# MLA attention scores computed straight from the fp32 queries and keys, with one uniform software-pipeline lag for both attention groups

A Trainium2 kernel in raw Bass, reviewed for correctness before it was run.

## The reference

~~~python
import jax, jax.numpy as jnp
from jax import lax
import numpy as np
D_MODEL = 1024
BATCH = 1
SEQ = 512
DEPTH = 2
N_META = 16
BLOCK = 128
WINDOW = 128
ROPE_THETA = 10000.0
EPS = 1e-6
NEG = -1e30
SWA_HEADS = 8
SWA_KV_HEADS = 2
SWA_HEAD_DIM = 64
SWA_GROUP = SWA_HEADS // SWA_KV_HEADS
MLA_HEADS = 8
MLA_Q_RANK = 256
MLA_KV_RANK = 128
MLA_NOPE_DIM = 64
MLA_ROPE_DIM = 32
MLA_V_DIM = 64
MLA_QK_DIM = MLA_NOPE_DIM + MLA_ROPE_DIM
SWA_Q_W = SWA_HEADS * SWA_HEAD_DIM
SWA_KV_W = SWA_KV_HEADS * SWA_HEAD_DIM
MLA_OUT_W = MLA_HEADS * MLA_V_DIM
MIX_W = SWA_Q_W + MLA_OUT_W
IN_W = SWA_Q_W + 2 * SWA_KV_W + MLA_Q_RANK + MLA_KV_RANK + MLA_ROPE_DIM
D_FF = -(-8 * D_MODEL // (3 * 256)) * 256
kernel_name = "hymba_swa_sink_mla_hybrid"
def rmsnorm(x, g):
    xf = x.astype(jnp.float32)
    y = xf * lax.rsqrt(jnp.mean(xf * xf, axis=-1, keepdims=True) + EPS)
    return (y * g.astype(jnp.float32)).astype(x.dtype)
def rope(x, pos):
    d = x.shape[-1]
    inv = ROPE_THETA ** (-jnp.arange(0, d, 2, dtype=jnp.float32) / d)
    ang = pos[:, None] * inv[None, :]
    cos = jnp.cos(ang)[:, None, :]
    sin = jnp.sin(ang)[:, None, :]
    xf = x.astype(jnp.float32)
    x1, x2 = xf[..., : d // 2], xf[..., d // 2:]
    return jnp.concatenate([x1 * cos - x2 * sin, x2 * cos + x1 * sin], -1).astype(x.dtype)
def swa_sink_attention(q, k, v, sinks, key_valid):
    B, T, _, D = q.shape
    nb = T // BLOCK
    qb = q.reshape(B, nb, BLOCK, SWA_KV_HEADS, SWA_GROUP, D)
    kb = k.reshape(B, nb, BLOCK, SWA_KV_HEADS, D)
    vb = v.reshape(B, nb, BLOCK, SWA_KV_HEADS, D)
    prev = lambda a: jnp.concatenate([jnp.zeros_like(a[:, :1]), a[:, :-1]], axis=1)
    kw = jnp.concatenate([prev(kb), kb], axis=2)
    vw = jnp.concatenate([prev(vb), vb], axis=2)
    s = jnp.einsum("bnqhgd,bnkhd->bhgnqk", qb, kw,
                   preferred_element_type=jnp.float32) * (D ** -0.5)
    qpos = jnp.arange(T).reshape(nb, BLOCK)
    kpos = jnp.concatenate([qpos - BLOCK, qpos], axis=1)
    kv_ok = key_valid.reshape(nb, BLOCK)
    kv_ok = jnp.concatenate(
        [jnp.concatenate([jnp.zeros((1, BLOCK), bool), kv_ok[:-1]], 0), kv_ok], 1)
    diff = qpos[:, :, None] - kpos[:, None, :]
    mask = (diff >= 0) & (diff < WINDOW) & kv_ok[:, None, :]
    s = jnp.where(mask, s, NEG)
    sink = jnp.broadcast_to(
        sinks.astype(jnp.float32).reshape(SWA_KV_HEADS, SWA_GROUP)[None, :, :, None, None, None],
        s.shape[:-1] + (1,))
    p = jax.nn.softmax(jnp.concatenate([s, sink], axis=-1), axis=-1)[..., :-1]
    o = jnp.einsum("bhgnqk,bnkhd->bnqhgd", p.astype(v.dtype), vw)
    return o.reshape(B, T, SWA_HEADS * D)
def causal_block_attention(q, k, v, key_valid):
    B, T, H, dqk = q.shape
    nb = T // BLOCK
    scale = dqk ** -0.5
    qb = jnp.moveaxis(q.reshape(B, nb, BLOCK, H, dqk), 1, 0)
    kpos = jnp.arange(T)
    def one_block(args):
        qblk, i = args
        s = jnp.einsum("bqhd,bkhd->bhqk", qblk, k,
                       preferred_element_type=jnp.float32) * scale
        qpos = i * BLOCK + jnp.arange(BLOCK)
        mask = (kpos[None, :] <= qpos[:, None]) & key_valid[None, :]
        p = jax.nn.softmax(jnp.where(mask, s, NEG), axis=-1)
        return jnp.einsum("bhqk,bkhd->bqhd", p.astype(v.dtype), v)
    o = lax.map(one_block, (qb, jnp.arange(nb)))
    return jnp.moveaxis(o, 0, 1).reshape(B, T, H * v.shape[-1])
def setup_inputs(seed: int = 0) -> dict:
    key = jax.random.key(seed)
    ks = jax.random.split(key, 20)
    f32 = jnp.float32
    nrm = lambda k, shape, scale: jax.random.normal(k, shape, f32) * scale
    gain = lambda k, shape: 1.0 + 0.02 * jax.random.normal(k, shape, f32)
    return {
        "x": nrm(ks[0], (BATCH, SEQ, D_MODEL), 1.0),
        "meta_tokens": nrm(ks[1], (N_META, D_MODEL), 1.0),
        "attn_norm": gain(ks[2], (DEPTH, D_MODEL)),
        "w_in": nrm(ks[3], (DEPTH, D_MODEL, IN_W), D_MODEL ** -0.5),
        "q_norm": gain(ks[4], (DEPTH, MLA_Q_RANK)),
        "w_q_up": nrm(ks[5], (DEPTH, MLA_Q_RANK, MLA_HEADS * MLA_QK_DIM), MLA_Q_RANK ** -0.5),
        "kv_norm": gain(ks[6], (DEPTH, MLA_KV_RANK)),
        "w_kv_up": nrm(ks[7], (DEPTH, MLA_KV_RANK, MLA_HEADS * (MLA_NOPE_DIM + MLA_V_DIM)),
                        MLA_KV_RANK ** -0.5),
        "sinks": nrm(ks[8], (DEPTH, SWA_HEADS), 1.0),
        "out_norm_swa": gain(ks[9], (DEPTH, SWA_Q_W)),
        "out_norm_mla": gain(ks[10], (DEPTH, MLA_OUT_W)),
        "w_o": nrm(ks[11], (DEPTH, MIX_W, D_MODEL), MIX_W ** -0.5),
        "ffn_norm": gain(ks[12], (DEPTH, D_MODEL)),
        "w_gate": nrm(ks[13], (DEPTH, D_MODEL, D_FF), D_MODEL ** -0.5),
        "w_up": nrm(ks[14], (DEPTH, D_MODEL, D_FF), D_MODEL ** -0.5),
        "w_down": nrm(ks[15], (DEPTH, D_FF, D_MODEL), D_FF ** -0.5),
        "final_norm": gain(ks[16], (D_MODEL,)),
    }
def reference(x, meta_tokens, attn_norm, w_in, q_norm, w_q_up, kv_norm, w_kv_up, sinks,
              out_norm_swa, out_norm_mla, w_o, ffn_norm, w_gate, w_up, w_down, final_norm):
    B, S, D = x.shape
    front = (-N_META) % BLOCK
    back = (-S) % BLOCK
    T = front + N_META + S + back
    h = jnp.concatenate([
        jnp.zeros((B, front, D), x.dtype),
        jnp.broadcast_to(meta_tokens.astype(x.dtype)[None], (B, N_META, D)),
        x,
        jnp.zeros((B, back, D), x.dtype)], axis=1)
    idx = jnp.arange(T)
    key_valid = (idx >= front) & (idx < front + N_META + S)
    pos = (idx - front).astype(jnp.float32)
    o1 = SWA_Q_W
    o2 = o1 + SWA_KV_W
    o3 = o2 + SWA_KV_W
    o4 = o3 + MLA_Q_RANK
    o5 = o4 + MLA_KV_RANK
    for l in range(DEPTH):
        u = rmsnorm(h, attn_norm[l])
        proj = u @ w_in[l]
        q_a = rope(proj[..., :o1].reshape(B, T, SWA_HEADS, SWA_HEAD_DIM), pos)
        k_a = rope(proj[..., o1:o2].reshape(B, T, SWA_KV_HEADS, SWA_HEAD_DIM), pos)
        v_a = proj[..., o2:o3].reshape(B, T, SWA_KV_HEADS, SWA_HEAD_DIM)
        out_a = swa_sink_attention(q_a, k_a, v_a, sinks[l], key_valid)
        q_b = (rmsnorm(proj[..., o3:o4], q_norm[l]) @ w_q_up[l]).reshape(
            B, T, MLA_HEADS, MLA_QK_DIM)
        kv_b = (rmsnorm(proj[..., o4:o5], kv_norm[l]) @ w_kv_up[l]).reshape(
            B, T, MLA_HEADS, MLA_NOPE_DIM + MLA_V_DIM)
        k_rope = rope(proj[..., o5:][:, :, None, :], pos)
        q_full = jnp.concatenate(
            [q_b[..., :MLA_NOPE_DIM], rope(q_b[..., MLA_NOPE_DIM:], pos)], axis=-1)
        k_full = jnp.concatenate(
            [kv_b[..., :MLA_NOPE_DIM],
             jnp.broadcast_to(k_rope, (B, T, MLA_HEADS, MLA_ROPE_DIM))], axis=-1)
        v_b = kv_b[..., MLA_NOPE_DIM:]
        out_b = causal_block_attention(q_full, k_full, v_b, key_valid)
        mix = jnp.concatenate([rmsnorm(out_a, out_norm_swa[l]),
                               rmsnorm(out_b, out_norm_mla[l])], axis=-1)
        h = h + mix @ w_o[l]
        u = rmsnorm(h, ffn_norm[l])
        h = h + (jax.nn.silu(u @ w_gate[l]) * (u @ w_up[l])) @ w_down[l]
    h = rmsnorm(h, final_norm)
    start = front + N_META
    return h[:, start:start + S]
_drawn_inputs = setup_inputs
def setup_inputs(seed=0):
    import zlib
    import numpy as np
    out = dict(_drawn_inputs(seed))
    spreads = {}
    factors = {'q_norm': 5.653,
     'kv_norm': 2.779,
     'sinks': 3.827,
     'out_norm_swa': 3.731,
     'out_norm_mla': 3.743,
     'ffn_norm': 4.056,
     'final_norm': 2.84}
    for name, (base, spread) in spreads.items():
        noise = np.random.default_rng([zlib.crc32(name.encode()), seed]).standard_normal(out[name].shape)
        drawn = base * np.exp(spread * noise) if base else spread * noise
        out[name] = __import__('jax').numpy.asarray(drawn.astype(out[name].dtype))
    for name, factor in factors.items():
        out[name] = (out[name] * factor).astype(out[name].dtype)
    return out
~~~

## The kernel before

This version passed the check below.

Parts that the change does not touch are left out, as marked.

~~~python
from contextlib import ExitStack
import numpy as np
import concourse.bass as bass
from concourse import mybir
F32 = mybir.dt.float32
F32R = mybir.dt.float32r
ALU = mybir.AluOpType
ACT = mybir.ActivationFunctionType
AX = mybir.AxisListType
P = 128
D_MODEL = 1024
DEPTH = 2
N_META = 16
SEQ = 512
T = N_META + SEQ
NB = SEQ // P
EPS = 1e-6
NEG = -1e30
HEADS = 8
SWA_DIM = 64
Q_RANK = 256
KV_RANK = 128
NOPE = 64
ROPE = 32
V_DIM = 64
SWA_SCALE = SWA_DIM ** -0.5
MLA_SCALE = (NOPE + ROPE) ** -0.5
D_FF = -(-8 * D_MODEL // (3 * 256)) * 256
KT = D_MODEL // P
FT = D_FF // P
UNIT = KT * P
CHUNK = T // 2
U_IN, U_KV, U_Q, U_O, U_GU, U_DOWN = 0, 10, 11, 13, 21, 21 + 2 * FT
DOWN_PARTS = (6, 6, 5, 5)
DOWN_AT = (0, 6, 12, 17)
UNITS = U_DOWN + KT * len(DOWN_PARTS)
RAW, SPLIT = 4, 2
O_UNITS = [(0, 0), (2, 0), (0, 1), (2, 1), (4, 0), (6, 0), (4, 1), (6, 1)]
S_RING, PT_BANK, O_BANK = 4, 5, 7
S_LONG = 512 - (T - P)
STAT_AT, MIX_AT = 42, 48
META_AT, META_BANK = (1, 21), 4
PROJ = ["kva", "S1", "kr", "qa0", "qa1", "Skv", "KRS", "ka", "Sq", "q0", "q1", "q2", "q3", "va",
        "n0", "n1", "n2", "n3", "VA", "V0", "V1", "VM", "H0", "H1", "H2", "H3", "H4", "H5", "H6", "H7"]
ACT_DRAIN = ["n0", "n1", "n2", "n3"]
DRAIN = ["S1", "kva"] + [name for name in PROJ[2:] if name not in ACT_DRAIN]
UNIT_OF = {"kva": 0, "kr": 1, "qa0": 2, "qa1": 3, "ka": 4, "q0": 5, "q1": 6, "q2": 7, "q3": 8, "va": 9}
A_G = len(PROJ)
A_O = A_G + 2
A_F = A_O + KT
A_D = A_F + 2 * FT + 1
ACCS = A_D + KT
STAT_TILES = [KT, 1, 2, 4, 4, KT]
ST_ATTN, ST_KV, ST_Q, ST_SWA, ST_MLA, ST_FFN = range(6)
STATS = len(STAT_TILES)
C_ID, C_ONES, C_SEL, C_MASK, C_COS, C_SIN, C_TBL = 0, 128, 256, 320, 576, 576 + T, 576 + 2 * T
C_END = 576 + 3 * T
G_ATTN, G_FFN, G_Q, G_KV, G_SWA, G_MLA, G_SINK, G_LAYER = 0, 8, 16, 18, 19, 23, 27, 35
G_FINAL = DEPTH * G_LAYER
G_EPS = G_FINAL + KT
def build(nc, xT, consts, gains, w_in, w_kv, w_q, w_o, w_gate, w_up, w_down, out):
    ctx = ExitStack()
    with ctx:
        base = nc.sbuf_base
        at = [-(-base // 64) * 64]
        def place(name, shape, dt=F32, offset=None):
            size = 4 * int(np.prod(shape[1:]))
            if offset is None:
# ... lines 69 to 71 left out
        def sem(name):
            return ctx.enter_context(nc.semaphore(name))
# ... lines 74 to 82 left out
        x1 = at[0]
        at[0] = x0
        q_swa = place("q_swa", [P, 4, T])
        k_swa = place("k_swa", [P, 2, T])
        v_swa = place("v_swa", [P, NB, P])
        v_swa_meta = place("v_swa_meta", [N_META, P])
        mix_at = at[0]
        q_mla = place("q_mla", [P, HEADS, T])
        k_mla = place("k_mla", [P, HEADS, T])
        q_lo = place("q_lo", [P, HEADS, T], F32R, offset=mix_at)
        k_lo = place("k_lo", [P, HEADS, T], F32R, offset=mix_at + 4 * HEADS * T)
        mix_hi_a = place("mix_hi_a", [P, 4, T], F32R, offset=x0)
        mix_hi_b = place("mix_hi_b", [P, 4, T], F32R, offset=mix_at)
        mix_lo_b = place("mix_lo_b", [P, 4, T], F32R, offset=mix_at + 4 * KT * T)
        v_mla = place("v_mla", [P, NB, HEADS * V_DIM])
        v_mla_meta = place("v_mla_meta", [N_META, HEADS * V_DIM])
        soft_at = at[0]
        probs = place("probs", [P, S_RING, T + 1])
        pT = place("pT", [P, 2, P + NB * P])
        vT_swa = place("vT_swa", [P, T], offset=soft_at)
# ... lines 103 to 129 left out
        neg_max = place("neg_max", [P, S_RING])
        row_sum = place("row_sum", [P, S_RING])
        warm = place("warm", [P, 5 * DEPTH])
        inv_sum = place("inv_sum", [P, S_RING])
        ms = place("ms", [N_META, HEADS, N_META + 1], offset=z)
        mrow = place("mrow", [N_META, 3, HEADS], offset=z + 640)
        mpT = place("mpT", [N_META, HEADS * N_META], offset=z + 768)
        assert at[0] <= nc.sbuf_usable_end, (at[0], nc.sbuf_usable_end)
        kr_t, kr_sum = rot_a, tbl_r[0:64, :]
        q_hi, k_hi = u_hi, u_lo
        first_sq = q_mla
        final = place("final", [P, KT, SEQ], offset=x0)
        ident = cst[:, C_ID:C_ID + P]
        ones = cst[:, C_ONES:C_ONES + P]
        sel = cst[0:64, C_SEL:C_SEL + 64]
        cos_t = cst[:, C_COS:C_COS + T]
        sin_t = cst[:, C_SIN:C_SIN + T]
        tbl = cst[:, C_TBL:C_TBL + T]
        ps = ctx.enter_context(nc.psum_tensor("ps", [P, 8, 512], F32))
# ... lines 149 to 167 left out
        tables_ready = sem("tables_ready")
        latent_ready = sem("latent_ready")
        ch_ready = sem("ch_ready")
        c_ready = sem("c_ready")
        swap_ready = sem("swap_ready")
        rot_step = sem("rot_step")
        krope_ready = sem("krope_ready")
        n_copied = sem("n_copied")
        keys_padded = sem("keys_padded")
        part_hi = sem("part_hi")
        part_lo = sem("part_lo")
        s_ready = sem("s_ready")
        sink_put = sem("sink_put")
        max_ready = sem("max_ready")
        exp_ready = sem("exp_ready")
        inv_ready = sem("inv_ready")
        p_ready = sem("p_ready")
        pT_done = sem("pT_done")
        pT_copied = sem("pT_copied")
        pv_done = sem("pv_done")
# ... lines 188 to 200 left out
        def unit0(L):
            return L * UNITS
        def acc0(L):
            return L * ACCS
        def stat(L, k):
            return L * STATS + k
        def made0(L, k):
            return L * sum(STAT_TILES) + sum(STAT_TILES[:k])
        def added0(L, k):
            return made0(L, k) + stat(L, k)
        def stat_acc(L, k):
# ... lines 212 to 218 left out
        def wait_used(eng, n, it=0):
            L, r = divmod(n, UNITS)
            if r >= U_DOWN:
# ... lines 222 to 224 left out
                else:
                    eng.wait_ge(acc_ready, it + (acc0(L) + A_D + m + 1))
                return
            if r >= U_GU:
# ... lines 229 to 236 left out
            else:
                a = PROJ.index({U_KV: "VM", U_Q: "H3", U_Q + 1: "H7"}.get(r) or
                               next(k for k, u in UNIT_OF.items() if u == r))
            eng.wait_ge(acc_ready, it * 4 + (acc0(L) + a + 1))
        def first(L):
            return 0 if L < DEPTH - 1 else N_META
        def chunks(L):
# ... lines 244 to 260 left out
                for p in range(4):
                    for half in range(2):
                        head = p + 4 * half if g == 0 else 2 * p + half
                        for b in range(NB):
                            yield g, head, b, p, half
        BLOCKS = list(attn_blocks())
        GB = len(BLOCKS) // 2
        def due(i, lag):
            return [x for x in (i - lag - 1, i - lag)
                    if 0 <= x < len(BLOCKS) and i == x + lag + (x < GB)]
        def key_range(g, b):
            diag = N_META + P * b
            if g == 0 and b:
                return diag - P, 2 * P, [b - 1, b], False
            return 0, diag + P, list(range(b + 1)), True
        def s_bank(g, b):
            return b if g == 0 else (4, 0, 1, 3)[b]
        def s_view(g, b, n):
            if g and b == NB - 1:
# ... lines 280 to 297 left out
        def ffn_u(dve, u_part, L, m, f):
            g = L * G_LAYER + G_FFN + m
            dve.wait_ge(drained, acc0(L) + A_O + m + 1)
            u_part(m, gn[:, g:g + 1], f, 2 * KT * L + KT + m)
        block = ctx.enter_context(nc.Block())
        @block.sync
        def _(sp):
            def load(n, src, width=UNIT, it=0):
                slot = n % RAW
                if n >= RAW:
                    sp.wait_ge(lo_ready, it * 4 + (n - RAW + 1))
                sp.dma_start(raw[:, slot, 0:width], src).then_inc(raw_landed[slot], 16)
            for k in range(KT):
                if k == 0:
# ... lines 312 to 333 left out
                with sp.Fori(0, KT) as i:
                    for c, (k0, kn) in enumerate(zip(DOWN_AT, DOWN_PARTS)):
                        load(n0 + U_DOWN + c, w_down[L, i, :, k0 * P:(k0 + kn) * P], kn * P, it=i)
            for m in range(KT):
                sp.wait_ge(final_ready, m + 1)
                sp.dma_start(out[m], final[:, m, :]).then_inc(stored, 16)
            sp.wait_ge(stored, 16 * KT)
        @block.gpsimd
        def _(pool):
            def clear(L, k):
                wait_sum_read(pool, L, k)
                pool.memset(sq_sum[:, :], 0.0).then_inc(sq_added, 1)
            def add(L, k, j):
                f = 0 if k < ST_SWA else first(L)
                pool.wait_ge(sq_made, made0(L, k) + j + 1)
                pool.wait_ge(sq_added, added0(L, k) + j + 1)
                src = first_sq[:, j, :] if L == 0 and k == ST_ATTN else sq[:, :]
                pool.tensor_tensor(sq_sum[:, f:], sq_sum[:, f:], src[:, f:], ALU.add).then_inc(sq_added, 1)
            def sums(L, k):
                clear(L, k)
                for j in range(STAT_TILES[k]):
                    add(L, k, j)
            def attention_parts(L):
                clear(L, ST_SWA)
                pool.wait_ge(sq_added, added0(L, ST_SWA) + 1)
                for i in range(2 * HEADS):
                    whole, hi_, lo_ = ((q_mla, q_hi, q_lo), (k_mla, k_hi, k_lo))[i % 2]
                    pool.wait_ge(part_hi, 2 * HEADS * L + i + 1)
                    if L or i:
                        pool.wait_ge(part_lo, 2 * HEADS * L + i)
                    pool.tensor_tensor(lo_[:, i // 2, :], whole[:, i // 2, :], f32(hi_[:, i // 2, :]),
                                       ALU.subtract).then_inc(part_lo, 1)
                    if i == 11:
                        pool.wait_ge(part_lo, 2 * HEADS * L + i + 1)
                        add(L, ST_SWA, 0)
                        pool.wait_ge(sq_added, added0(L, ST_SWA) + 2)
                pool.wait_ge(part_lo, 2 * HEADS * (L + 1))
                for j in range(1, STAT_TILES[ST_SWA]):
                    add(L, ST_SWA, j)
            def product(f, L, par, step=0):
                pool.wait_ge(silu_done, step + (L * FT + f + 1))
                pool.wait_ge(drained, step * 2 + (acc0(L) + A_F + 2 * f + 3))
                t = first(L)
                pool.tensor_tensor(up[:, par, t:], gate[:, par, t:], up[:, par, t:], ALU.mult)\
                    .then_inc(prod_ready, 1)
            sums(0, ST_ATTN)
            for L in range(DEPTH):
                if L:
                    pool.wait_ge(acc_ready, acc0(L))
                pool.wait_ge(sq_added, added0(L, ST_KV))
                pool.memset(k_swa[64:P, 0, :], 0.0).then_inc(keys_padded, 1)
                pool.wait_ge(keys_padded, 2 * L + 1)
                pool.memset(k_swa[0:64, 1, :], 0.0).then_inc(keys_padded, 1)
                pool.wait_ge(keys_padded, 2 * L + 2)
                for k in (ST_KV, ST_Q):
                    sums(L, k)
                attention_parts(L)
                for k in (ST_MLA, ST_FFN):
                    sums(L, k)
                with pool.Fori(0, FT // 2) as i:
                    for c in range(2):
                        product(c, L, c, step=i * 2)
                f = first(L)
                a0, m0 = added0(L + 1, 0), made0(L + 1, 0)
                wait_sum_read(pool, L + 1, 0)
                pool.memset(sq_sum[:, :], 0.0).then_inc(sq_added, 1)
                with pool.Fori(0, KT) as i:
                    pool.wait_ge(sq_made, i + m0 + 1)
                    pool.wait_ge(sq_added, i + a0 + 1)
                    pool.tensor_tensor(sq_sum[:, f:], sq_sum[:, f:], sq[:, f:], ALU.add).then_inc(sq_added, 1)
        @block.scalar
        def _(act):
            def hi(n, width=UNIT, it=0):
# ... lines 407 to 409 left out
                act.activation(w_hi[:, n % SPLIT, 0:width], raw[:, n % RAW, 0:width], ACT.Copy)\
                   .then_inc(hi_ready, 1)
            def square(src, L, k, j, f=0, step=0):
                act.wait_ge(sq_added, step + (added0(L, k) + j + 1))
                if not isinstance(step, int):
                    act.nop(nofuse=True)
                act.activation(sq[:, f:], src, ACT.Square).then_inc(sq_made, 1)
            def gained(m, gain, f):
                act.activation(u_hi[:, m, f:], h[:, m, f:], ACT.Copy, scale=gain).then_inc(uh_ready, 1)
            def root(L, k, a, slot, count, f_layer):
                act.wait_ge(acc_ready, a + 1)
# ... lines 421 to 427 left out
            def latent_squares(L, j, k, jj):
                act.wait_ge(drained, acc0(L) + drain_rank(["kva", "qa0", "qa1"][j]))
                square(c_raw[:, j, :], L, k, jj)
            def latent_hi(L, j):
                act.wait_ge(latent_ready, 3 * L + j + 1)
                act.activation(c_hi[:, j, :], c_raw[:, j, :], ACT.Copy).then_inc(ch_ready, 1)
            def rotary_keys(L, j):
                act.wait_ge(drained, acc0(L) + drain_rank("KRS"))
                act.activation(k_mla[64:P, 2 * j:2 * j + 2, :], kr_sum.unsqueeze(1).broadcast_to([64, 2, T]),
                               ACT.Copy).then_inc(krope_ready, 1)
            def nope(L, j):
                a = PROJ.index(f"n{j}")
                act.wait_ge(acc_ready, acc0(L) + a + 1)
                s = a % 4
                for e in range(2):
                    ins = act.activation(k_mla[0:64, 2 * j + e, :].rearrange("p (c n) -> p c n", c=2),
                                         ps[64 * e:64 * e + 64, 2 * s:2 * s + 2, 0:CHUNK], ACT.Copy)
                ins.then_inc(n_copied, 1)
            loads = iter(range(5 * DEPTH))
            def load_table(function):
                c = next(loads)
                act.activation(warm[:, c:c + 1], ones[:, 0:1], function)
            def swap(L, name, scale, before):
                a = PROJ.index(name)
                s = a % 4
                act.wait_ge(acc_ready, acc0(L) + a + 1)
                if before:
                    act.wait_ge(drained, acc0(L) + drain_rank(before))
                for qd in range(4):
                    o = 32 * (qd ^ 1)
# ... lines 458 to 461 left out
            def attention(L):
                u0, f = L * len(BLOCKS), first(L)
                def copy_pT(i):
                    g, _, b, _, _ = BLOCKS[i]
                    U = u0 + i
                    w = len(pieces(g, b))
                    act.wait_ge(pT_done, U + 1)
                    if U >= 2:
                        act.wait_ge(pv_done, U - 1)
                    act.activation(pT[:, U % 2, 0:w * P], turned(U, 0, w), ACT.Copy).then_inc(pT_copied, 1)
                def exponential(i):
                    g, _, b, _, _ = BLOCKS[i]
                    U = u0 + i
                    n = key_range(g, b)[1] + (1 if g == 0 else 0)
                    c = U % S_RING
                    act.wait_ge(max_ready, U + 1)
                    if U >= S_RING:
                        act.wait_ge(pT_done, U - S_RING + 1)
                    act.activation(probs[:, c, 0:n], s_view(g, b, n), ACT.Exp, bias=neg_max[:, c:c + 1],
                                   accum_out=row_sum[:, c:c + 1]).then_inc(exp_ready, 1)
                act.wait_ge(drained, acc0(L) + A_G)
                act.wait_ge(n_copied, len(ACT_DRAIN) * (L + 1))
                act.wait_ge(krope_ready, 4 * (L + 1))
                for i in range(len(BLOCKS) + 4):
                    if i < 2 * HEADS:
                        src, dst = ((q_mla, q_hi), (k_mla, k_hi))[i % 2]
                        act.activation(dst[:, i // 2, :], src[:, i // 2, :], ACT.Copy).then_inc(part_hi, 1)
                    for x in due(i, 3):
                        copy_pT(x)
                    if i < len(BLOCKS):
                        exponential(i)
                    for g in range(2 if L < DEPTH - 1 else 0):
                        if i == META_AT[g] + 2:
                            meta_exponential(L, g)
                    for x in due(i, 6):
                        if x % 8 == 7:
# ... lines 498 to 511 left out
            def mix_part(L, t):
                f = first(L)
                act.wait_ge(mixf_ready, L * KT + t + 1)
                act.activation(mix_tile("hi", t)[:, f:], oT[:, t, f:], ACT.Copy).then_inc(mixh_ready, 1)
            def meta_exponential(L, g):
                w = N_META + (1 if g == 0 else 0)
                act.wait_ge(m_dve, 20 * L + 10 * g + 4)
                act.activation(ms[:, :, 0:w], ms[:, :, 0:w], ACT.Exp).then_inc(m_exp, 1)
            for m in range(KT):
                if m == 0:
                    act.wait_ge(first_landed, 16)
                    act.activation(w_hi[:, 0, 0:UNIT // 2], raw[:, 0, 0:UNIT // 2], ACT.Copy).then_inc(first_hi, 1)
                    act.wait_ge(consts_landed, 16)
                if m == 1:
                    act.wait_ge(raw_landed[0], 16)
                    act.activation(w_hi[:, 0, UNIT // 2:], raw[:, 0, UNIT // 2:], ACT.Copy).then_inc(hi_ready, 1)
                act.wait_ge(h_landed[m], 16)
                gained(m, gn[:, G_ATTN + m:G_ATTN + m + 1], 0)
                act.activation(first_sq[:, m, :], h[:, m, :], ACT.Square).then_inc(sq_made, 1)
                if m == 3:
                    hi(1)
# ... lines 533 to 622 left out
        def _(dve):
# ... lines 624 to 674 left out
            def latent_lo(L, j):
                dve.wait_ge(ch_ready, 3 * L + j + 1)
                dve.tensor_tensor(c_lo[:, j, :], c_raw[:, j, :], f32(c_hi[:, j, :]), ALU.subtract)\
                   .then_inc(c_ready, 1)
            def values(L, name, dst, dst_meta):
                s = proj_wait(L, name)
                dve.tensor_copy(dst, ps[:, 2 * s, :].rearrange("p (b n) -> p b n", b=NB))
                dve.tensor_copy(dst_meta, ps[0:N_META, 2 * s + 1, 0:P]).then_inc(drained, 1)
            def meta_masked(L, g):
# ... lines 684 to 690 left out
                scores = ps[0:N_META, META_BANK, 0:256].rearrange("p (h n) -> p h n", h=HEADS)[:, :, 0:N_META]
                dve.tensor_tensor(ms[:, :, 0:N_META], scores, mask, ALU.add).then_inc(m_dve, 1)
                dve.wait_ge(m_dve, n0 + 2)
                dve.tensor_reduce(mrow[:, 0, :], ms[:, :, 0:w], AX.X, ALU.max).then_inc(m_dve, 1)
                dve.wait_ge(m_dve, n0 + 3)
                dve.tensor_tensor(ms[:, :, 0:w], ms[:, :, 0:w],
                                  mrow[:, 0, :].unsqueeze(2).broadcast_to([N_META, HEADS, w]),
                                  ALU.subtract).then_inc(m_dve, 1)
            def meta_probs(L, g):
                n0 = 20 * L + 10 * g
                w = N_META + (1 if g == 0 else 0)
                dve.wait_ge(m_exp, 2 * L + g + 1)
                dve.tensor_reduce(mrow[:, 1, :], ms[:, :, 0:w], AX.X, ALU.add).then_inc(m_dve, 1)
                dve.wait_ge(m_dve, n0 + 5)
                dve.reciprocal(mrow[:, 2, :], mrow[:, 1, :]).then_inc(m_dve, 1)
# ... lines 706 to 709 left out
            def meta_turned(L, g):
                dve.wait_ge(m_pe, 3 * (2 * L + g) + 2)
                dve.tensor_copy(mpT[:, :], ps[0:N_META, META_BANK, 256:256 + HEADS * N_META]).then_inc(m_dve, 1)
            def meta_out(L, g):
                dve.wait_ge(m_pe, 3 * (2 * L + g) + 3)
# ... lines 715 to 717 left out
            def attention(L):
                u0, f = L * len(BLOCKS), first(L)
                def put_sink(i):
                    g, head, b, _, _ = BLOCKS[i]
                    n = key_range(g, b)[1]
                    col = L * G_LAYER + G_SINK + head
                    dve.wait_ge(s_ready, u0 + i + 1)
                    dve.tensor_copy(ps[:, b, n:n + 1], gn[:, col:col + 1]).then_inc(sink_put, 1)
                def row_max(i):
                    g, head, b, _, _ = BLOCKS[i]
                    U = u0 + i
# ... lines 729 to 731 left out
                    if g == 0:
                        n += 1
                        dve.wait_ge(sink_put, L * GB + i + 1)
                    if U >= S_RING:
                        dve.wait_ge(exp_ready, U - S_RING + 1)
                    dve.tensor_reduce(neg_max[:, c:c + 1], s_view(g, b, n), AX.X, ALU.max, negate=True)\
                       .then_inc(max_ready, 1)
                def invert(i):
                    U = u0 + i
# ... lines 741 to 745 left out
                def normalise(i):
                    g, _, b, _, _ = BLOCKS[i]
                    U = u0 + i
                    c = U % S_RING
                    dve.wait_ge(inv_ready, U + 1)
                    cols = probs[:, c, 0:key_range(g, b)[1]]
                    dve.tensor_scalar(cols, cols, inv_sum[:, c:c + 1], None, ALU.mult).then_inc(p_ready, 1)
                def copy_o(p):
                    dve.wait_ge(pv_done, u0 + 8 * p + 8)
                    dve.tensor_copy(oT[:, p, N_META:], ps[:, O_BANK, :]).then_inc(o_copied, 1)
                put_sink(0)
                for i in range(len(BLOCKS) + 4):
                    for x in due(i, 5):
                        if x % 8 == 7:
                            copy_o(x // 8)
                    if i <= GB:
                        for x in due(i, 1):
                            invert(x)
                        row_max(i)
                        for x in due(i, 1):
                            normalise(x)
# ... lines 767 to 785 left out
            def mix_full(L, t):
                f, g = first(L), t // 4
                gain = gn[:, L * G_LAYER + G_SWA + t:][:, 0:1]
                if t % 4 == 0:
                    dve.wait_ge(r_ready, stat(L, ST_SWA + g) + 1)
                dve.scalar_tensor_tensor(out=oT[:, t, f:], in0=oT[:, t, f:], scalar=gain, in1=(r_kv, r_q)[g][:, f:],
                                         op0=ALU.mult, op1=ALU.mult).then_inc(mixf_ready, 1)
            dve.wait_ge(first_hi, 1)
            dve.tensor_tensor(w_lo[:, 0, 0:UNIT // 2], raw[:, 0, 0:UNIT // 2], f32(w_hi[:, 0, 0:UNIT // 2]),
                              ALU.subtract).then_inc(first_lo, 1)
            dve.wait_ge(consts_landed, 16)
            for m in range(KT):
                if m == 2:
                    dve.wait_ge(hi_ready, 1)
                    dve.tensor_tensor(w_lo[:, 0, UNIT // 2:], raw[:, 0, UNIT // 2:], f32(w_hi[:, 0, UNIT // 2:]),
                                      ALU.subtract).then_inc(lo_ready, 1)
                dve.wait_ge(h_landed[m], 16)
                u_part(m, gn[:, G_ATTN + m:G_ATTN + m + 1], 0, m)
# ... lines 804 to 808 left out
            for L in range(DEPTH):
# ... lines 810 to 812 left out
                lo(n0 + 2)
                dve.wait_ge(r_ready, stat(L, ST_ATTN) + 1)
                scaled(L, "kva", c_raw[:, 0, :], r_main[:, :]).then_inc(drained, 1)
                dve.tensor_tensor(tbl_r[64:P, :], tbl[64:P, :], r_main[64:P, :], ALU.mult).then_inc(tables_ready, 1)
# ... lines 817 to 953 left out
        def _(pe):
# ... lines 955 to 971 left out
            def statistics(L, k, slot, f_layer):
                pe.wait_ge(sq_added, added0(L, k) + STAT_TILES[k] + 1 if k or L < DEPTH else
                           added0(DEPTH, 0) + KT + 1)
                ones_product(slot, f_layer, 0).then_inc(acc_ready, 1)
            def project(L):
                n0, a0 = unit0(L), acc0(L)
                for a, name in enumerate(PROJ):
                    slot = a % 4
                    if a >= 4:
                        before = PROJ[:a - 3]
                        pe.wait_ge(drained, a0 + max(drain_rank(x) for x in before if x in DRAIN))
                        if "n0" in before:
                            pe.wait_ge(n_copied, len(ACT_DRAIN) * L + sum(x in ACT_DRAIN for x in before))
                    if name in UNIT_OF:
                        n = n0 + UNIT_OF[name]
# ... lines 987 to 1000 left out
                    elif name == "KRS":
                        pe.wait_ge(drained, a0 + drain_rank("kr"))
                        for c in range(2):
                            mm = pe.matmul(ps[64:P, 2 * slot + c, 0:CHUNK], sel,
                                           kr_t[0:64, c * CHUNK:(c + 1) * CHUNK], start=True, stop=True)
                        mm.then_inc(acc_ready, 1)
                    elif name == "VA":
                        pe.wait_ge(drained, a0 + drain_rank("va"))
                        for b in range(NB):
                            pe.transpose(ps[:, 2 * slot, P * b:P * b + P],
# ... lines 1011 to 1031 left out
                    else:
                        j = int(name[1])
                        n = n0 + U_Q + j // 4
                        if j % 4 == 0:
                            pe.wait_ge(lo_ready, n + 1)
                        at_ = (j % 4) * 2 * P
                        mm = split_products(acc_outs(slot, 0), n, [(at_, 1, P), (at_ + P, 2, P)],
                                            (c_hi, c_lo), True, True)
                        mm.then_inc(acc_ready, 1)
            def qk(out_, g, head, q0, qn, k0, kn, end):
                if g == 0:
                    return pe.matmul(out_, q_swa[:, head % 4, q0:q0 + qn], k_swa[:, head // 4, k0:k0 + kn],
                                     start=True, stop=end)
                for y, (q, k) in enumerate(((q_hi, k_hi), (q_hi, k_lo), (q_lo, k_hi))):
                    mm = pe.matmul(out_, q[:, head, q0:q0 + qn], k[:, head, k0:k0 + kn],
                                   start=y == 0, stop=end and y == 2)
                return mm
            def v_rows(g, head, b):
                c = 64 * (head // 4) if g == 0 else 64 * head
                if b is None:
                    return (v_swa_meta if g == 0 else v_mla_meta)[:, c:c + 64]
                return (v_swa if g == 0 else v_mla)[:, b, c:c + 64]
            def meta_scores(L, g):
                if g:
                    pe.wait_ge(m_dve, 20 * L + 10)
                    pe.wait_ge(part_lo, 2 * HEADS * (L + 1))
                for head in range(HEADS):
                    mm = qk(ps[0:N_META, META_BANK, 32 * head:32 * head + N_META], g, head,
                            0, N_META, 0, N_META, True)
                mm.then_inc(m_pe, 1)
            def meta_turn(L, g):
                pe.wait_ge(m_dve, 20 * L + 10 * g + 7)
                for head in range(HEADS):
                    c = 256 + N_META * head
                    mm = pe.transpose(ps[0:N_META, META_BANK, c:c + N_META], ms[:, head, 0:N_META],
                                      cst[0:N_META, C_ID:C_ID + N_META])
                mm.then_inc(m_pe, 1)
            def meta_outputs(L, g):
# ... lines 1070 to 1077 left out
            def attention(L):
                u0 = L * len(BLOCKS)
                def scores(i):
                    g, head, b, _, _ = BLOCKS[i]
                    U = u0 + i
                    k0, n, _, _ = key_range(g, b)
                    if i >= S_RING:
                        pe.wait_ge(exp_ready, U - S_RING + 1)
                        if i == GB + NB - 1:
                            pe.wait_ge(exp_ready, u0 + GB)
                        if g and b == 0 and i > GB + S_RING:
                            pe.wait_ge(pT_copied, U - S_RING)
                    q0 = N_META + P * b
                    if g and b == 0:
                        pe.wait_ge(part_lo, 2 * (HEADS * L + head + 1))
                    if i == GB and L < DEPTH - 1:
                        pe.wait_ge(m_dve, 20 * L + 20)
                    if g and b == NB - 1:
                        qk(ps[:, 2, S_LONG:512], g, head, q0, P, 0, n - P, True)
                        qk(ps[:, 3, 0:P], g, head, q0, P, n - P, P, False)
                        out_, m0 = ps[:, 3, 0:P], P
                    else:
                        qk(ps[:, s_bank(g, b), 0:n], g, head, q0, P, k0, n, False)
                        masked = min(n, 2 * P) if g == 0 else P
                        out_, m0 = ps[:, s_bank(g, b), n - masked:n], 2 * P - masked
                    pe.matmul(out_, ident_r[:, :], mask_r[:, m0:2 * P], start=False, stop=True)\
                      .then_inc(s_ready, 1)
                def turn(i):
                    g, _, b, _, _ = BLOCKS[i]
                    U = u0 + i
                    pe.wait_ge(p_ready, U + 1)
                    if i >= 2:
                        pe.wait_ge(pT_copied, U - 1)
                    if g and b == NB - 1 and i < len(BLOCKS) - 1:
                        pe.wait_ge(exp_ready, U + 2)
# ... lines 1113 to 1115 left out
                def outputs(i):
                    g, head, b, p, half = BLOCKS[i]
                    U = u0 + i
                    _, _, blocks, meta = key_range(g, b)
                    pe.wait_ge(pT_copied, U + 1)
                    if i % 8 == 0 and U:
                        pe.wait_ge(o_copied, U // 8)
# ... lines 1123 to 1125 left out
                        pe.matmul(o, v_rows(g, head, None), pT[0:N_META, U % 2, 0:P], start=True, stop=False)
                    for x, kb in enumerate(blocks):
                        mm = pe.matmul(o, v_rows(g, head, kb), pT[:, U % 2, c0 + P * x:c0 + P * x + P],
                                       start=x == 0 and not meta, stop=x == len(blocks) - 1)
                    mm.then_inc(pv_done, 1)
                pe.wait_ge(drained, acc0(L) + drain_rank("H6"))
                scores(0)
                scores(1)
                pe.wait_ge(drained, acc0(L) + A_G)
                for i in range(len(BLOCKS) + 4):
                    for x in (i + 1, i + 2):
                        if x < len(BLOCKS) and x == i + (2 if x < GB else 1):
                            scores(x)
                    if i == STAT_AT:
                        pe.wait_ge(pT_copied, u0 + STAT_AT - 2)
                        statistics(L, ST_SWA, "pT", L)
                        pe.wait_ge(rms_ready, stat(L, ST_SWA) + 1)
                    for x in due(i, 2):
                        turn(x)
                    for x in due(i, 4):
                        outputs(x)
                    for g in range(2 if L < DEPTH - 1 else 0):
                        for step, work in ((0, meta_scores), (4, meta_turn), (7, meta_outputs)):
                            if i == META_AT[g] + step:
                                work(L, g)
            for L in range(DEPTH):
# ... lines 1152 to 1154 left out
                pe.wait_ge(keys_padded, 2 * L + 2)
                pe.wait_ge(krope_ready, 4 * (L + 1))
                attention(L)
                def unit(n, slot, tiles, rhs, begin, end, step=0):
                    pe.wait_ge(lo_ready, step + (n + 1))
                    split_products(acc_outs(slot, L), n, tiles, rhs, begin, end)\
                        .then_inc(acc_ready if end else unit_used, 1)
                whole = [(k * P, k, P) for k in range(KT)]
                mix = (lambda t: mix_tile("hi", t), lambda t: mix_tile("lo", t))
                pe.wait_ge(mix_ready, L * KT + 4)
                for j, (m0, half) in enumerate(O_UNITS):
                    n = n0 + U_O + j
                    pe.wait_ge(lo_ready, n + 1)
                    for k in range(4):
                        if half:
                            pe.wait_ge(mix_ready, L * KT + 4 + k + 1)
                        for m in (m0, m0 + 1):
                            if not half and k == 0 and m >= 4:
                                pe.wait_ge(drained, a0 + A_O + m - 3)
                            if not half and k == 0 and m == 3:
                                pe.wait_ge(o_copied, 8 * L + 8)
# ... lines 1176 to 1182 left out
                    if j == 0:
                        statistics(L, ST_MLA, "pT", L)
                        pe.wait_ge(rms_ready, stat(L, ST_MLA) + 1)
                a1 = a0 + A_F
                for j, i_acc in enumerate((0, 2, 3, 4)):
                    if i_acc < 4:
                        pe.wait_ge(drained, a0 + A_O + 4 + i_acc + 1)
                    if j == 0:
                        pe.wait_ge(lo_ready, n0 + U_GU + 1)
# ... lines 1192 to 1195 left out
                        mm.then_inc(acc_ready, 1)
                        pe.wait_ge(drained, a0 + A_O + 4 + 2)
                        statistics(L, ST_FFN, 1, L)
                        continue
# ... lines 1200 to 1207 left out
                with pe.Fori(0, KT // 2) as i:
                    for c in range(2):
                        pe.wait_ge(drained, i * 2 + (a2 + c - 1))
                        for x, (k0, kn) in enumerate(zip(DOWN_AT, DOWN_PARTS)):
                            pe.wait_ge(act_ready, L * FT + k0 + kn)
                            unit(n0 + U_DOWN + 4 * c + x, 1 + c, [(k * P, k0 + k, P) for k in range(kn)],
                                 (act_hi, act_lo), x == 0, x == 3, step=i * 8)
# ... lines 1215 to 1245 left out
def _tiles(w, k_tiles):
    L, K, M = w.shape
# ... lines 1248 to 1254 left out
def kernel(x, meta_tokens, attn_norm, w_in, q_norm, w_q_up, kv_norm, w_kv_up, sinks,
# ... lines 1256 to 1285 left out
    args = [nc.dram_tensor(k, a.shape, mybir.dt.from_np(a.dtype), kind="ExternalInput").ap()
            for k, a in arrays.items()]
    args.append(nc.dram_tensor("out_t", (KT, P, SEQ), F32, kind="ExternalOutput").ap())
# ... lines 1289 to 1292 left out
~~~

## The change

The MLA scores no longer split each query and key head into high and low fp32r parts on ScalarE and GpSimd. TensorE now multiplies `q_mla` and `k_mla` directly in fp32, as it already does for the sliding-window heads. The tiles `q_lo` and `k_lo`, the semaphores and the GpSimd work that served the split are removed. Both halves of the attention pipeline share one lag rule (`i == x + lag + 1`), the three attention loops grow by one trip, and the MLA meta-token step moves earlier because it no longer waits for the low parts.

~~~diff
--- before.py
+++ after.py
@@ -38,9 +38,9 @@
 O_UNITS = [(0, 0), (2, 0), (0, 1), (2, 1), (4, 0), (6, 0), (4, 1), (6, 1)]
 S_RING, PT_BANK, O_BANK = 4, 5, 7
 S_LONG = 512 - (T - P)
 STAT_AT, MIX_AT = 42, 48
-META_AT, META_BANK = (1, 21), 4
+META_AT, META_BANK = (1, 14), 4
 PROJ = ["kva", "S1", "kr", "qa0", "qa1", "Skv", "KRS", "ka", "Sq", "q0", "q1", "q2", "q3", "va",
         "n0", "n1", "n2", "n3", "VA", "V0", "V1", "VM", "H0", "H1", "H2", "H3", "H4", "H5", "H6", "H7"]
 ACT_DRAIN = ["n0", "n1", "n2", "n3"]
 DRAIN = ["S1", "kva"] + [name for name in PROJ[2:] if name not in ACT_DRAIN]
@@ -88,10 +88,8 @@
         v_swa_meta = place("v_swa_meta", [N_META, P])
         mix_at = at[0]
         q_mla = place("q_mla", [P, HEADS, T])
         k_mla = place("k_mla", [P, HEADS, T])
-        q_lo = place("q_lo", [P, HEADS, T], F32R, offset=mix_at)
-        k_lo = place("k_lo", [P, HEADS, T], F32R, offset=mix_at + 4 * HEADS * T)
         mix_hi_a = place("mix_hi_a", [P, 4, T], F32R, offset=x0)
         mix_hi_b = place("mix_hi_b", [P, 4, T], F32R, offset=mix_at)
         mix_lo_b = place("mix_lo_b", [P, 4, T], F32R, offset=mix_at + 4 * KT * T)
         v_mla = place("v_mla", [P, NB, HEADS * V_DIM])
@@ -135,9 +133,8 @@
         mrow = place("mrow", [N_META, 3, HEADS], offset=z + 640)
         mpT = place("mpT", [N_META, HEADS * N_META], offset=z + 768)
         assert at[0] <= nc.sbuf_usable_end, (at[0], nc.sbuf_usable_end)
         kr_t, kr_sum = rot_a, tbl_r[0:64, :]
-        q_hi, k_hi = u_hi, u_lo
         first_sq = q_mla
         final = place("final", [P, KT, SEQ], offset=x0)
         ident = cst[:, C_ID:C_ID + P]
         ones = cst[:, C_ONES:C_ONES + P]
@@ -173,10 +170,8 @@
         rot_step = sem("rot_step")
         krope_ready = sem("krope_ready")
         n_copied = sem("n_copied")
         keys_padded = sem("keys_padded")
-        part_hi = sem("part_hi")
-        part_lo = sem("part_lo")
         s_ready = sem("s_ready")
         sink_put = sem("sink_put")
         max_ready = sem("max_ready")
         exp_ready = sem("exp_ready")
@@ -266,9 +261,9 @@
         BLOCKS = list(attn_blocks())
         GB = len(BLOCKS) // 2
         def due(i, lag):
             return [x for x in (i - lag - 1, i - lag)
-                    if 0 <= x < len(BLOCKS) and i == x + lag + (x < GB)]
+                    if 0 <= x < len(BLOCKS) and i == x + lag + 1]
         def key_range(g, b):
             diag = N_META + P * b
             if g == 0 and b:
                 return diag - P, 2 * P, [b - 1, b], False
@@ -339,38 +334,18 @@
                 sp.dma_start(out[m], final[:, m, :]).then_inc(stored, 16)
             sp.wait_ge(stored, 16 * KT)
         @block.gpsimd
         def _(pool):
-            def clear(L, k):
+            def sums(L, k):
+                f = 0 if k < ST_SWA else first(L)
+                a0 = added0(L, k)
                 wait_sum_read(pool, L, k)
                 pool.memset(sq_sum[:, :], 0.0).then_inc(sq_added, 1)
-            def add(L, k, j):
-                f = 0 if k < ST_SWA else first(L)
-                pool.wait_ge(sq_made, made0(L, k) + j + 1)
-                pool.wait_ge(sq_added, added0(L, k) + j + 1)
-                src = first_sq[:, j, :] if L == 0 and k == ST_ATTN else sq[:, :]
-                pool.tensor_tensor(sq_sum[:, f:], sq_sum[:, f:], src[:, f:], ALU.add).then_inc(sq_added, 1)
-            def sums(L, k):
-                clear(L, k)
                 for j in range(STAT_TILES[k]):
-                    add(L, k, j)
-            def attention_parts(L):
-                clear(L, ST_SWA)
-                pool.wait_ge(sq_added, added0(L, ST_SWA) + 1)
-                for i in range(2 * HEADS):
-                    whole, hi_, lo_ = ((q_mla, q_hi, q_lo), (k_mla, k_hi, k_lo))[i % 2]
-                    pool.wait_ge(part_hi, 2 * HEADS * L + i + 1)
-                    if L or i:
-                        pool.wait_ge(part_lo, 2 * HEADS * L + i)
-                    pool.tensor_tensor(lo_[:, i // 2, :], whole[:, i // 2, :], f32(hi_[:, i // 2, :]),
-                                       ALU.subtract).then_inc(part_lo, 1)
-                    if i == 11:
-                        pool.wait_ge(part_lo, 2 * HEADS * L + i + 1)
-                        add(L, ST_SWA, 0)
-                        pool.wait_ge(sq_added, added0(L, ST_SWA) + 2)
-                pool.wait_ge(part_lo, 2 * HEADS * (L + 1))
-                for j in range(1, STAT_TILES[ST_SWA]):
-                    add(L, ST_SWA, j)
+                    pool.wait_ge(sq_made, made0(L, k) + j + 1)
+                    pool.wait_ge(sq_added, a0 + j + 1)
+                    src = first_sq[:, j, :] if L == 0 and k == ST_ATTN else sq[:, :]
+                    pool.tensor_tensor(sq_sum[:, f:], sq_sum[:, f:], src[:, f:], ALU.add).then_inc(sq_added, 1)
             def product(f, L, par, step=0):
                 pool.wait_ge(silu_done, step + (L * FT + f + 1))
                 pool.wait_ge(drained, step * 2 + (acc0(L) + A_F + 2 * f + 3))
                 t = first(L)
@@ -384,12 +359,9 @@
                 pool.memset(k_swa[64:P, 0, :], 0.0).then_inc(keys_padded, 1)
                 pool.wait_ge(keys_padded, 2 * L + 1)
                 pool.memset(k_swa[0:64, 1, :], 0.0).then_inc(keys_padded, 1)
                 pool.wait_ge(keys_padded, 2 * L + 2)
-                for k in (ST_KV, ST_Q):
-                    sums(L, k)
-                attention_parts(L)
-                for k in (ST_MLA, ST_FFN):
+                for k in (ST_KV, ST_Q, ST_SWA, ST_MLA, ST_FFN):
                     sums(L, k)
                 with pool.Fori(0, FT // 2) as i:
                     for c in range(2):
                         product(c, L, c, step=i * 2)
@@ -478,15 +450,9 @@
                     if U >= S_RING:
                         act.wait_ge(pT_done, U - S_RING + 1)
                     act.activation(probs[:, c, 0:n], s_view(g, b, n), ACT.Exp, bias=neg_max[:, c:c + 1],
                                    accum_out=row_sum[:, c:c + 1]).then_inc(exp_ready, 1)
-                act.wait_ge(drained, acc0(L) + A_G)
-                act.wait_ge(n_copied, len(ACT_DRAIN) * (L + 1))
-                act.wait_ge(krope_ready, 4 * (L + 1))
-                for i in range(len(BLOCKS) + 4):
-                    if i < 2 * HEADS:
-                        src, dst = ((q_mla, q_hi), (k_mla, k_hi))[i % 2]
-                        act.activation(dst[:, i // 2, :], src[:, i // 2, :], ACT.Copy).then_inc(part_hi, 1)
+                for i in range(len(BLOCKS) + 5):
                     for x in due(i, 3):
                         copy_pT(x)
                     if i < len(BLOCKS):
                         exponential(i)
@@ -753,9 +719,9 @@
                 def copy_o(p):
                     dve.wait_ge(pv_done, u0 + 8 * p + 8)
                     dve.tensor_copy(oT[:, p, N_META:], ps[:, O_BANK, :]).then_inc(o_copied, 1)
                 put_sink(0)
-                for i in range(len(BLOCKS) + 4):
+                for i in range(len(BLOCKS) + 5):
                     for x in due(i, 5):
                         if x % 8 == 7:
                             copy_o(x // 8)
                     if i <= GB:
@@ -1037,28 +1003,27 @@
                         at_ = (j % 4) * 2 * P
                         mm = split_products(acc_outs(slot, 0), n, [(at_, 1, P), (at_ + P, 2, P)],
                                             (c_hi, c_lo), True, True)
                         mm.then_inc(acc_ready, 1)
-            def qk(out_, g, head, q0, qn, k0, kn, end):
+            def q_rows(g, head, c0, cn):
                 if g == 0:
-                    return pe.matmul(out_, q_swa[:, head % 4, q0:q0 + qn], k_swa[:, head // 4, k0:k0 + kn],
-                                     start=True, stop=end)
-                for y, (q, k) in enumerate(((q_hi, k_hi), (q_hi, k_lo), (q_lo, k_hi))):
-                    mm = pe.matmul(out_, q[:, head, q0:q0 + qn], k[:, head, k0:k0 + kn],
-                                   start=y == 0, stop=end and y == 2)
-                return mm
+                    return q_swa[:, head % 4, c0:c0 + cn]
+                return q_mla[:, head, c0:c0 + cn]
+            def k_rows(g, head, c0, cn):
+                if g == 0:
+                    return k_swa[:, head // 4, c0:c0 + cn]
+                return k_mla[:, head, c0:c0 + cn]
             def v_rows(g, head, b):
                 c = 64 * (head // 4) if g == 0 else 64 * head
                 if b is None:
                     return (v_swa_meta if g == 0 else v_mla_meta)[:, c:c + 64]
                 return (v_swa if g == 0 else v_mla)[:, b, c:c + 64]
             def meta_scores(L, g):
                 if g:
                     pe.wait_ge(m_dve, 20 * L + 10)
-                    pe.wait_ge(part_lo, 2 * HEADS * (L + 1))
                 for head in range(HEADS):
-                    mm = qk(ps[0:N_META, META_BANK, 32 * head:32 * head + N_META], g, head,
-                            0, N_META, 0, N_META, True)
+                    mm = pe.matmul(ps[0:N_META, META_BANK, 32 * head:32 * head + N_META],
+                                   q_rows(g, head, 0, N_META), k_rows(g, head, 0, N_META), start=True, stop=True)
                 mm.then_inc(m_pe, 1)
             def meta_turn(L, g):
                 pe.wait_ge(m_dve, 20 * L + 10 * g + 7)
                 for head in range(HEADS):
@@ -1086,19 +1051,17 @@
                         if i == GB + NB - 1:
                             pe.wait_ge(exp_ready, u0 + GB)
                         if g and b == 0 and i > GB + S_RING:
                             pe.wait_ge(pT_copied, U - S_RING)
-                    q0 = N_META + P * b
-                    if g and b == 0:
-                        pe.wait_ge(part_lo, 2 * (HEADS * L + head + 1))
+                    q = q_rows(g, head, N_META + P * b, P)
                     if i == GB and L < DEPTH - 1:
                         pe.wait_ge(m_dve, 20 * L + 20)
                     if g and b == NB - 1:
-                        qk(ps[:, 2, S_LONG:512], g, head, q0, P, 0, n - P, True)
-                        qk(ps[:, 3, 0:P], g, head, q0, P, n - P, P, False)
+                        pe.matmul(ps[:, 2, S_LONG:512], q, k_rows(g, head, 0, n - P), start=True, stop=True)
+                        pe.matmul(ps[:, 3, 0:P], q, k_rows(g, head, n - P, P), start=True, stop=False)
                         out_, m0 = ps[:, 3, 0:P], P
                     else:
-                        qk(ps[:, s_bank(g, b), 0:n], g, head, q0, P, k0, n, False)
+                        pe.matmul(ps[:, s_bank(g, b), 0:n], q, k_rows(g, head, k0, n), start=True, stop=False)
                         masked = min(n, 2 * P) if g == 0 else P
                         out_, m0 = ps[:, s_bank(g, b), n - masked:n], 2 * P - masked
                     pe.matmul(out_, ident_r[:, :], mask_r[:, m0:2 * P], start=False, stop=True)\
                       .then_inc(s_ready, 1)
@@ -1131,14 +1094,14 @@
                 pe.wait_ge(drained, acc0(L) + drain_rank("H6"))
                 scores(0)
                 scores(1)
                 pe.wait_ge(drained, acc0(L) + A_G)
-                for i in range(len(BLOCKS) + 4):
+                for i in range(len(BLOCKS) + 5):
                     for x in (i + 1, i + 2):
                         if x < len(BLOCKS) and x == i + (2 if x < GB else 1):
                             scores(x)
                     if i == STAT_AT:
-                        pe.wait_ge(pT_copied, u0 + STAT_AT - 2)
+                        pe.wait_ge(pT_copied, u0 + STAT_AT - 3)
                         statistics(L, ST_SWA, "pT", L)
                         pe.wait_ge(rms_ready, stat(L, ST_SWA) + 1)
                     for x in due(i, 2):
                         turn(x)
~~~

## The check

The check is the build for the chip, then a run in the instruction-level simulator with its race detector on. The run must end, and the outputs must be finite and agree with the reference within bounds. The ways it can end:

A. it passes
B. a data race: two accesses to the same memory (SBUF, PSUM or DRAM) that nothing orders, a PSUM bank conflict among them
C. a semaphore race: a wait that different increments can meet, or an increment or clear that is not ordered with a wait and can change what the wait sees
D. deadlock or hang: instructions wait on each other for ever, whether the build finds the cycle, the simulator stops, or the run times out
E. NaN or inf turns up in an output or on the way
F. wrong values: finite, but they differ from the reference by more than the check allows
G. a read of memory that was never written or still holds another tile's data, or an access out of bounds
H. the build refuses the kernel: no space, an operand or instruction that the hardware rules do not allow, or a check of the builder such as low-precision accumulation
I. the chip stops the program with an error

## The review, before the run

**Operands of the new matmuls.** `q_lo` and `k_lo` lay exactly over `q_mla` and `k_mla` (offsets `mix_at` and `mix_at + 4 * HEADS * T`), so the low parts used to destroy the originals. Nothing overwrites them during attention now.
- PE waits `drained, acc0(L) + A_G` before its loop, which covers `q_mla`.
- `krope_ready, 4 * (L + 1)` covers rows 64 and up of `k_mla`.
- For H7 the `before` list holds n0 to n3, so `n_copied >= 4L + 4` covers the lower rows.
- The old hi copies read all 128 partitions, so every row is written.
- fp32 products followed by the fp32r mask product in one accumulation group is already the SWA form.
- The widest output is 400 columns at 112..511 of bank 2, within one bank.

**Removed ScalarE waits.** ACT no longer waits for `A_G`, `n_copied` and `krope_ready` before its loop. Its first write is `probs`, which lies over `vT_swa`. `exponential(0)` waits `max_ready`. DVE raises that after its own projection drains and after `s_ready`, which PE raises after the VA transposes. The order still holds by transitivity.

**Lags.** For block x: invert and normalise run at x+2, turn at x+3, `copy_pT` at x+4, outputs at x+5 and `copy_o` at x+6. Block 63 has its outputs at trip 68, the last of `range(len(BLOCKS) + 5)`. Its `copy_o` at 69 stays outside the loop, just as 68 did under the old range of 68 trips. PE, ACT and DVE all have the new bound.

**Ring of four.** `exponential(i)` needs turn(i-4), now at PE trip i-1. That turn needs normalise(i-4) at DVE trip i-2. Scores(i) for MLA also sit at PE trip i-1, ahead of that turn, and, the waits for bank 4 apart, need only exp(i-4). There is no cycle. `row_sum`, `neg_max` and the `pT` halves keep their waits.

**Bank 4.** Turn(35), with five pieces, runs at PE trip 38 and waits for exp(36). Scores(40) at trip 39 waits `pT_copied >= 36`. `copy_pT(35)` is the first work of ACT trip 39 and needs turn(35) and outputs(33), both from PE trip 38. It is ordered and live.

**Statistics in the turn banks.** At trip 42 PE has turned up to block 38 (trip 41), so `STAT_AT - 3` = 39 copies is exact. `copy_pT(38)` falls in ACT trip 42, the same trip in which the old count was reached. Turn(39) comes after `rms_ready`. The root's position is not shown, but the window it must occupy is unchanged: after the copies of trip 42 and before `copy_pT` of trip 43.

**Meta tokens.** The g=1 steps on PE are now at 14, 18 and 21. The scores wait `m_dve >= 20L + 10`, the end of the g=0 sequence, whose last PE step is at 8. Scores(32) still wait `20L + 20` before taking bank 4. `ms`, `mrow` and `mpT` were already in use on both sides of this window.

**O bank.** Outputs(40) at PE 45 needs `copy_o(4)`, first in DVE trip 45, which needs outputs(39) at PE 44. Safe.

**GpSimd sums.** `sums(L, ST_SWA)` makes one memset and four adds, the same `sq_added` total as before. ACT squares arrive at trips 14, 22, 30 and 38, before the statistics. MLA squares move to 46, 54 and 62, and the clear they wait for follows the SWA statistics.

**Reuse of `u_hi`, `u_lo` and the mix tiles.** Attention no longer touches `u_hi` and `u_lo`. `mix_hi_b` and `mix_lo_b` cover the same bytes whose readers finish before the MLA statistics.

**Numerics.** Full fp32 replaces three fp32r products, so accuracy should not fall.

Least trusted: the `STAT_AT` handoff of the turn banks, since part of the ACT and DVE code around it is not shown. A leftover reference to a deleted name there would stop the build, but no visible line has one.

Chances: A 87%, B 4%, C 1%, D 4%, E 0.5%, F 1%, G 0.5%, H 1.5%, I 0.5%.

Forecast: A.

## The result

The version passed the check.

## Why

The version passed: it built, the run ended, the race detector stayed quiet and the values agreed. The counts below use 64 blocks per layer with `GB` = 32, and block numbers are local to a layer.

**Operands.** The old `q_lo` and `k_lo` lay over `q_mla` and `k_mla`. With them gone, the fp32 originals survive until the scores read them. PE waits `pe.wait_ge(drained, acc0(L) + A_G)` before its loop and `krope_ready` before `attention(L)`. Its wait on `n_copied` already reached all four copies of the layer before H7, because `PROJ[:26]` contains n0 to n3. So dropping `part_lo` removed no order that the fp32 operands needed.

**ScalarE's dropped waits.** The first ring write is `exponential(0)` into `probs`, which shares bytes with `vT_swa`. It waits for `max_ready`. That maximum follows `s_ready` from a PE instruction issued after the VA transposes.

**Lags.** `due` now gives `i == x + lag + 1` for every block. The first 32 blocks already had this lag, so only the MLA half moved. Turn runs at x+3, `copy_pT` at x+4 and outputs at x+5. Outputs(63) falls in trip 68, the last of `range(len(BLOCKS) + 5)`. With the old bound of 68 trips it would never be issued, and a wait for all 64 outputs in `copy_o` could not be met in the first layer (not run).

**Bank 4.** `turn(35)` is issued at PE trip 38. `scores(40)` comes first in trip 39 and waits `pT_copied, U - S_RING`, that is, for the copy of block 35. That copy also needs outputs(33), at PE trip 38. The turn and the outputs it needs therefore lie earlier in PE order, by one trip. A further trip of lag would put `turn(35)` in trip 39 behind `scores(40)`. PE would then wait for a copy whose turn stands later in its own stream (not run).

**Statistics.** At trip 42, PE reaches `if i == STAT_AT` before `turn(39)`. Blocks 0 to 38 have been turned, so `STAT_AT - 3` asks for 39 copies. Had the line kept `STAT_AT - 2`, PE would have waited for the copy of block 39. Its turn stands later in the same trip, so PE would have stopped (not run).

**Meta tokens.** `META_AT` now puts the second group's PE steps at trips 14, 18 and 21. The first group's last PE step is at trip 8. `pe.wait_ge(m_dve, 20 * L + 10)` still separates the groups, and `scores(32)` still waits for `20 * L + 20` before it takes bank 4.

**GpSimd.** `sums` raises `sq_added` once for the memset and four times for the adds of `ST_SWA`, the same total as before, so all later thresholds still fit.

**Numerics.** The fp32 products replace a three-term split that dropped the low-by-low term. The result shows agreement within the bounds, not the margin.

**Not settled.** Part of ScalarE's attention loop, where the root may stand, and DVE's branch for `i > GB` are left out. For them the pass itself is the evidence. Nothing shows whether the change is faster.

## On a chip

No chip run is shown, so speed and the chip's rounding of the fp32 score products stay open. The Trainium skill's PSUM page says that two engines in one bank and quadrant at once raise an error and can corrupt data. The semaphores counted above order bank 4 and the turn banks, but for the left-out ScalarE and DVE lines only the simulator pass speaks.

## The review in hindsight

The forecast was right. What decided it was the recount of the pipeline for the second half. The review placed turn, copy and outputs at x+3, x+4 and x+5, then tested the places that depend on those numbers, among them: the last trip of the loops, `scores(40)` against the copy of block 35, and the copy count at `STAT_AT`.

It rightly gave least trust to the statistics handoff. There the changed constant is exact: 39 is the largest count already guaranteed by turns issued before the wait. The review supported the unseen root by showing that its window had not moved, which was a fair argument and was marked as resting on lines not shown.

It called the bank 4 handoff "ordered and live" without adding that one further trip of lag would break it. That is an omission of margin, not an error. No real flaw was found.

## What to carry to other kernels

When a pipeline lag changes, recompute every absolute count derived from it: loop bounds, copy thresholds at a fixed trip, and bank reuse waits. For each wait, check that nothing the awaited increment needs, directly or through the other engines, stands later in the waiting engine's own order. When a semaphore is removed, list the accesses it ordered and find for each the remaining wait that still covers it. Also check that the totals on shared counters are unchanged.
